# A change to a kernel

A Trainium2 kernel in raw Bass. Each change is traced through the code before it is run; then its result is given, and at the end why.

## The inputs

From the reference program:

~~~python
D_MODEL = 1024
BATCH = 1
SEQ = 512
DEPTH = 2
HEAD_DIM = 64
A_HEADS = 8
B_HEADS = 4
DILATED_CONFIGS = ((128, 1), (512, 4), (2048, 16))
MAX_WINDOW = 2048
Q_BLOCK = 128
A_WIDTH = A_HEADS * HEAD_DIM
B_QK_WIDTH = B_HEADS * 2 * HEAD_DIM
B_V_WIDTH = B_HEADS * 2 * HEAD_DIM
ATTN_IN = 3 * A_WIDTH + 2 * B_QK_WIDTH + B_V_WIDTH
ATTN_OUT = A_WIDTH + B_V_WIDTH
ATTN_SPLITS = (A_WIDTH, 2 * A_WIDTH, 3 * A_WIDTH, 3 * A_WIDTH + B_QK_WIDTH, 3 * A_WIDTH + 2 * B_QK_WIDTH)
LRU_WIDTH = D_MODEL
LRU_BLOCKS = 8
LRU_BLOCK_WIDTH = LRU_WIDTH // LRU_BLOCKS
LRU_C = 8.0
REC_CONV = 4
FFN_DIM = 3 * D_MODEL
FFN_CONV = 3
N_EVEN = (DEPTH + 1) // 2
N_ODD = DEPTH // 2
NORM_EPS = 1e-6
NEG_INF = -1e30
CHUNK = 64
A_HEADS_2 = 4
A_W = A_HEADS_2 * HEAD_DIM
A_LEFT_CHUNKS = 8
A_MAX_REL = 128
B_Q_LORA = 256
B_KV_LORA = 128
B_NOPE = 64
B_ROPE = 32
B_V = 64
ROPE_THETA = 10000.0
C_HEADS = 4
C_W = C_HEADS * HEAD_DIM
FORGET_BIAS_MEAN = 3.0
CONV_CH = 256
CONV_K = 31
N_BRANCH = 4
def setup_inputs(seed=0):
    out = dict(first_inputs(seed))
    for name, value in second_inputs(seed + 1).items():
        if name != "x":
            out[name + "_2"] = value
    return out
def setup_inputs(seed=0):
    import zlib
    import numpy as np
    out = dict(_drawn_inputs(seed))
    spreads = {}
    factors = {'a_q_norm': 8.0,
     'a_k_norm': 8.0,
     'b_q_norm': 3.624,
     'b_k_norm': 3.981,
     'b_sub_norm': 3.399,
     'b_lam_q1': 8.0,
     'rec_norm': 4.439,
     'rec_gate_a_b': 8.0,
     'rec_gate_x_b': 8.0,
     'ffn_conv_b': 4.51,
     'b_gate_2': 8.0,
     'rel_bias_2': 5.346,
     'g_q_lat_2': 8.0,
     'g_kv_lat_2': 8.0,
     'b_dw_2': 4.952,
     'g_conv_ln_2': 9.099,
     'b_conv_ln_2': 26.928,
     'b_forget_2': 34.472,
     'g_ffn_2': 2.755}
    for name, (base, spread) in spreads.items():
        noise = np.random.default_rng([zlib.crc32(name.encode()), seed]).standard_normal(out[name].shape)
        drawn = base * np.exp(spread * noise) if base else spread * noise
        out[name] = __import__('jax').numpy.asarray(drawn.astype(out[name].dtype))
    for name, factor in factors.items():
        out[name] = (out[name] * factor).astype(out[name].dtype)
    return out
~~~

## The kernel

This version passes the check below. Parts that the changes do not touch are left out, as marked.

~~~python
import math
from contextlib import ExitStack
import numpy as np
import concourse.bass as bass
from concourse import mybir
F32 = mybir.dt.float32
F32R = mybir.dt.float32r
I32 = mybir.dt.int32
ALU = mybir.AluOpType
ACT = mybir.ActivationFunctionType
P = 128
S = 512
# ... lines 13 to 24 left out
    def tick(self, *events, by=1):
        self.n += by
        for event in events:
            self.at[event] = self.n
        return self.sem, by
class Blank:
    def then_inc(self, sem, by):
        pass
    def wait_ge(self, sem, value):
        pass
# ... lines 35 to 41 left out
    def wait_ge(self, signal, event=None):
        value = signal.n if event is None else signal.at[event] if self.counted else signal.at.get(event, 0)
        if self.seen.get(signal, 0) < value:
            self.seen[signal] = value
            self.on.wait_ge(signal.sem, value)
# ... lines 47 to 88 left out
def program(nc, x_in, small_in, fixed_in, heads_in, rel_in, pos_in, out):
    lay, nsmall = small_layout()
    ctx = ExitStack()
    with ctx:
# ... lines 93 to 104 left out
        with nc.sbuf_tensor("att", [P, 32, S], F32) as att:
            pass
        hid = sb("hid", [P, 32, S], F32R)
# ... lines 108 to 114 left out
        tmp = sb("tmp", [P, 10, S])
# ... lines 116 to 122 left out
        banks = [ctx.enter_context(nc.psum_tensor(f"ps{i}", [P, S], F32)) for i in range(8)]
# ... lines 124 to 137 left out
        sp8, s1, s2, s3, s4 = (spb[:, i, :] for i in range(5))
# ... lines 139 to 158 left out
        low = signal("low")
# ... lines 160 to 165 left out
        taps = signal("taps")
        vec = signal("vec")
        step = signal("step")
# ... lines 169 to 171 left out
        def hi_lo(buf, k):
            return buf[:, 2 * k, :], buf[:, 2 * k + 1, :]
        xr = [hi_lo(xs, k) for k in range(8)]
# ... lines 175 to 190 left out
        def mat(name, layer, c0, kn=8, segs=None, lead=()):
            return [(name, (layer,) + lead, P * k, segs or [(c0, c0 + P)]) for k in range(kn)]
# ... lines 193 to 251 left out
        after = unit_steps(3)
# ... lines 253 to 255 left out
        for p, n, after in ((3, 3, unit_steps(4)), (4, 6, unit_steps(5)), (5, 10, vb_steps(0))):
# ... lines 257 to 264 left out
        after = unit_steps(7)
# ... lines 266 to 312 left out
        def first_slot(u):
            return [2 * u % 4, (2 * u + 1) % 4] if u < 4 else [u % 4]
        def blocks_of(u):
            return range(NB * u, NB * u + NB)
        tslots = [btab[:, 0, :], btab[:, 1, :], tmp[:, 8, :], tmp[:, 9, :]]
        def rel_table(k):
            return tmp[:, 1 + k, :]
        lat = [hi_lo(hid, 12 + n) for n in range(3)]
        uu = att[:, 22:24, :]
# ... lines 322 to 327 stand in the diff
            ring = {"banks": [5, 6, 7], "i": -1}
            def next_bank(key):
                ring["i"] = (ring["i"] + 1) % len(ring["banks"])
                bank_of[key] = ring["banks"][ring["i"]]
                return bank_of[key]
            def wait_bank(bank):
                if free[bank] is not None:
                    T.wait_ge(*free[bank])
            def linear(bank, group, specs, rhs, operand, k0=0, k1=None, between=None):
                k1 = len(specs) if k1 is None else k1
                for k in range(k0, k1):
                    key = (group, k)
                    if key not in place:
                        put(key, P, specs[k], (group, k0))
                    slab, at = place[key]
                    wh = w_hi[:, slab % NPAIR, at:at + P]
                    wl = w_lo[:, slab % NPAIR, at:at + P]
                    rh, rl = rhs[k]
                    T.wait_ge(w_low, slab)
                    operand(k)
                    if k == 0:
                        wait_bank(bank)
                    pe.matmul(banks[bank][:], wh, rh, start=(k == 0), stop=False)
                    pe.matmul(banks[bank][:], wh, rl, start=False, stop=False)
                    last = pe.matmul(banks[bank][:], wl, rh, start=False, stop=(k == len(specs) - 1))
                    done = ([group] if k == len(specs) - 1 else []) + ([("slab", slab)] if key in closes else [])
                    if done:
                        last.then_inc(*product.tick(*done))
                    if between:
                        between(k)
# ... lines 358 to 361 left out
            def x_chunk(m):
                return lambda k: T.wait_ge(low, ("x", m, k))
            def root(m):
                T.wait_ge(summed, (m, 7))
                T.wait_ge(ready, "ones")
                wait_bank(7)
                sum_over(7, ("root", m), one1024, [tmp[:, 0, :]])
                free[7] = (rooted, ("root", m))
            def root_by_token(m):
                T.wait_ge(inverse, ("root", m))
# ... lines 372 to 376 left out
            def values(group, specs, rhs, m, bank0):
                for k, spec in enumerate(specs):
# ... lines 379 to 386 left out
                    T.wait_ge(low, ("x", m, k))
# ... lines 388 to 442 left out
            def token_unit(key, j, bank, c0):
# ... lines 444 to 449 left out
                for k in range(4 * j, 4 * j + 4):
# ... lines 451 to 454 left out
                    T.wait_ge(low, ("x", 0, k))
# ... lines 456 to 503 left out
            def y_first(k):
                T.wait_ge(low, ("y", "first", k))
# ... lines 506 to 508 left out
            for what, a in steps0:
# ... lines 510 to 535 left out
                elif what == "submean":
# ... lines 537 to 540 left out
                    free[bk] = (rooted, ("sub", a))
                elif what == "out":
                    out_first(*a)
            for o in range(8):
                out_first(o, 0 if o == 6 else 7, 8)
                free[out_banks[o]] = (resid, ("attn", o))
            def square_sum(k):
                for c in [k - 1] if 0 < k < 7 else [6, 7] if k else []:
# ... lines 549 to 552 left out
                    t.then_inc(*mean.tick(*([("square", c)] + ([("root", 1)] if c == 7 else []))))
                if k == 7:
                    free[7] = (rooted, ("root", 1))
            def network(L, m):
                for part in range(2):
                    for c in range(12 * part, 12 * part + 12):
                        for half in range(2):
                            bank = (2 * c + half) % 6
                            first = c == 0 and half == 0
                            linear(bank, ("up", L, c, half), mat("ffn_w_up", L, P * (c + 24 * half)), xr, x_chunk(m),
                                   between=square_sum if first and m == 1 else None)
                            free[bank] = (taps, ("up", L, c, half))
                            if first and m != 1:
                                root(m)
                    for o in range(8):
                        bank = (0, 1, 2, 3)[o % 4]
                        linear(bank, ("down", L, part, o), mat("ffn_w_down", L, P * o, 24)[12 * part:12 * part + 12],
                               [hi_lo(hid, k) for k in range(12)],
# ... lines 571 to 607 stand in the diff
            network(1, 3)
            def hybrid(L):
                m = 4 + 2 * L
                va_segs = [(512, 768), (1696, 1952)]
                ring["i"] = -1
                at_slab["at"] = SLAB
                def plain(key, c0=0, segs=None):
                    bk = next_bank(key)
                    linear(bk, key, mat("w_in_2", L, c0, segs=segs), xr, x_chunk(m))
                    return bk
                def c_head(n, c0):
                    bk = plain(("c_head", L, n), c0)
                    free[bk] = (scaled, ("c_head", L, n))
                def gated(n, c):
                    b1, b2 = next_bank(("gate", L, n, c)), next_bank(("proj", L, n, c))
                    linear(b1, ("gate", L, n, c), mat("w_gate_2", L, 1024 * n + P * c), xr, x_chunk(m))
                    free[b1] = (act, ("gate", L, n, c))
                    linear(b2, ("proj", L, n, c), [("w_branch_2", (L, n), P * k, [(P * c, P * c + P)]) for k in range(2)],
                           [y[L, 2 * n], y[L, 2 * n + 1]], lambda k: T.wait_ge(low, ("y", L, 2 * n + k)))
                    free[b2] = (vec, ("gated", L, n, c))
                values(("va2", L), mat("w_in_2", L, 0, segs=va_segs), xr, m, 0)
                for b in range(NB):
                    free[b] = (moved if b % 2 else vec, ("va2", L, b))
                root(m)
                for what, a in steps2:
                    if what == "by_token":
                        root_by_token(m)
                    elif what == "latent":
                        bk = plain(("latent", L, a), (768, 896, 1024)[a])
                        free[bk] = (scaled, ("latent", L, a))
# ... lines 638 to 648 left out
                    elif what == "b_key":
# ... lines 650 to 653 left out
                        linear(bk, ("b_key", L, a), [("w_ukv_2", (L,), 0, [(128 * h, 128 * h + 64) for h in (2 * a, 2 * a + 1)])],
                               lat[2:3], lambda k: T.wait_ge(low, ("lat", L, 2)))
                        free[bk] = (vec, ("b_key", L, a))
                    elif what == "b_query":
                        q0 = 96 * a
                        bk = next_bank(("b_query", L, a))
                        linear(bk, ("b_query", L, a), [("w_uq_2", (L,), P * k, [(q0, q0 + 96), (q0 + 80, q0 + 96),
                                                                              (q0 + 64, q0 + 80)]) for k in range(2)],
                               lat[0:2], lambda k: T.wait_ge(low, ("lat", L, k)))
# ... lines 663 to 689 left out
                    elif what == "conv_mean":
                        T.wait_ge(taps, ("conv", L, 0, 30))
# ... lines 692 to 746 left out
                for o in range(8):
                    bank = (0, 1, 2, 3)[o % 4]
                    linear(bank, ("w_o", L, o), mat("w_o_2", L, P * o), [(hid[:, k, :], hid[:, 16 + k, :]) for k in range(8)],
                           lambda k: T.wait_ge(low, ("merged", L, k)))
                    free[bank] = (resid, ("w_o", L, o))
                for part in range(2):
# ... lines 753 to 758 left out
                    for o in range(8):
                        bank = (0, 1, 2, 3)[o % 4]
                        linear(bank, ("down2", L, part, o), mat("w_down_2", L, P * o, 32)[16 * part:16 * part + 16],
                               [hi_lo(hid, k) for k in range(16)],
                               lambda k: T.wait_ge(low, ("hid2", L, 16 * part + k)))
# ... lines 764 to 775 left out
            t.then_inc(*mean.tick(("root", 8)))
# ... lines 777 to 781 left out
        def scalar(A):
# ... lines 783 to 789 left out
            def weights(group, k0=0):
                for n in opens.get((group, k0), ()):
                    while high_done["n"] < min(n + NPAIR, NSLAB):
                        slab_high(high_done["n"])
                        high_done["n"] += 1
# ... lines 795 to 821 left out
            def root(m):
                A.wait_ge(mean, ("root", m))
                A.wait_ge(ready, "ones")
                if m > 1:
                    A.wait_ge(inverse, ("root", m - 1))
                ac.activation(tmp[:, 3, :], banks[7][:], ACT.Sqrt, bias=eps, scale=1.0).then_inc(*rooted.tick(("root", m)))
            def copy(dst, src, event, scale=1.0):
                ac.activation(dst, src, ACT.Copy, scale=scale).then_inc(*moved.tick(event))
            def take_high(dst, src, event):
                ac.activation(dst, src, ACT.Copy).then_inc(*high.tick(event))
# ... lines 832 to 865 left out
            def qk_root(p):
                A.wait_ge(vec, ("qk_mean", p))
                ac.activation(head_sum[p % 2], head_sum[p % 2], ACT.Sqrt).then_inc(*rooted.tick(("qk", p)))
# ... lines 869 to 880 left out
            ac.activation(le, banks[7][:, 0:2], ACT.Exp).then_inc(*act.tick("lam"))
            A.wait_ge(mean, "tokens")
            A.wait_ge(ready, "ones")
            ac.activation(rtok, banks[4][:, 0:NB], ACT.Sqrt, bias=eps, scale=1.0).then_inc(*rooted.tick("tokens"))
# ... lines 885 to 893 left out
            for what, a in steps0:
# ... lines 895 to 920 left out
                elif what == "submean":
                    A.wait_ge(mean, ("sub", a))
                    if a > 4:
                        A.wait_ge(low, ("y", "first", a - 1))
                    ac.activation(tmp[:, 2, :], banks[3][:], ACT.Sqrt, bias=eps,
                                  scale=1.0).then_inc(*rooted.tick(("sub", a)))
# ... lines 927 to 936 left out
            def softplus():
                A.wait_ge(vec, "softplus_in")
                ac.activation(s2, s2, ACT.Exp, scale=-1.0).then_inc(*act.tick("softplus"))
            def network(L, m):
                bc = lay["ffn_conv_b"][0] + 48 * L
                wc = lay["ffn_conv_w"][0] + 144 * L
                for part in range(2):
                    for c in range(12 * part, 12 * part + 12):
                        for half in range(2):
# ... lines 946 to 950 left out
                            if c >= 3:
                                A.wait_ge(low, ("hid", L, c - 3))
                            ac.activation(tmp[:, 4 + j % 6, :], banks[j % 6][:], ACT.Identity,
                                          bias=small[:, bc + ch:bc + ch + 1],
                                          scale=small[:, wc + 3 * ch + 2:wc + 3 * ch + 3]).then_inc(
                                *act.tick(("up", L, c, half)))
                        g = tmp[:, 4 + 2 * c % 6, :]
                        A.wait_ge(taps, ("up", L, c, 0))
                        ac.activation(g, g, ACT.Gelu_apprx_tanh).then_inc(*act.tick(("gelu", L, c)))
                        A.wait_ge(vec, ("hid", L, c))
                        if part:
                            A.wait_ge(product, ("down", L, 0, 7))
                        take_high(hi_lo(hid, c % 12)[0], g, ("hid", L, c))
# ... lines 964 to 975 left out
            def rec_gate(c):
                A.wait_ge(scaled, ("rec_g", c))
                ac.activation(att[:, c, :], banks[2 * (c % 2)][:], ACT.Gelu_apprx_tanh).then_inc(*act.tick(("rec_g", c)))
            def rec_in(c):
                A.wait_ge(scaled, ("rec_x", c))
                ac.activation(att[:, 8 + c, :], banks[2 * (c % 2) + 1][:], ACT.Identity, bias=col("rec_conv_b", c),
                              scale=col("rec_conv_w", 4 * c + 3)).then_inc(*act.tick(("rec_x", c)))
            def rec_high(c):
                A.wait_ge(taps, ("rec", c))
                take_high(hi_lo(hid, 8 + c % 2)[0], att[:, 8 + c, :], ("rec_x", c))
            def ring(c):
                return tuple(att[:, 20 + (3 * c + i) % 12, :] for i in range(3))
            def rec_1(c):
                e = ring(c)[0]
                A.wait_ge(product, ("rec_a", c))
                if c >= 4:
                    A.wait_ge(vec, ("rec_scan", c - 4))
                ac.activation(e, banks[4][:], ACT.Tanh, bias=hb[:, c:c + 1], scale=0.5).then_inc(*act.tick(("rec_a", c)))
                A.wait_ge(product, ("rec_i", c))
                ac.activation(banks[5][:], banks[5][:], ACT.Tanh, bias=hb[:, 8 + c:9 + c], scale=0.5).then_inc(
                    *act.tick(("rec_i", c)))
            def rec_t(c):
                e, t, gi = ring(c)
# ... lines 999 to 1065 stand in the diff
                if o:
                    square_chunk(3, o - 1)
            square_chunk(3, 7)
            network(1, 3)
            def hybrid(L):
                m = 4 + 2 * L
                def gated(n, c):
                    i = gate_seat[n, c]
                    weights(("gate", L, n, c))
                    weights(("proj", L, n, c))
# ... lines 1076 to 1078 left out
                    ac.activation(tmp[:, 6 + i % 2, :], banks[bank_of["gate", L, n, c]][:], ACT.Sigmoid,
                                  bias=col("b_gate", 32 * L + 8 * n + c)).then_inc(*act.tick(("gate", L, n, c)))
                weights(("va2", L))
                weights(("latent", L, 0))
                root(m)
                for what, a in steps2:
# ... lines 1085 to 1091 left out
                    elif what == "latent_norms":
                        for which in range(2):
                            A.wait_ge(mean, ("latent", L, which))
                            ac.activation(tmp[:, 4 + which, :], banks[bank_of["latent_norm", L, which]][:], ACT.Sqrt,
                                          bias=eps, scale=1.0).then_inc(*rooted.tick(("latent", L, which)))
                    elif what == "latent_parts":
                        for n in ((0, 1), (2,))[a]:
                            A.wait_ge(vec, ("lat", L, n))
                            take_high(lat[n][0], att[:, 8 + n, :], ("lat", L, n))
# ... lines 1101 to 1118 left out
                    elif what == "d_input":
                        c, half = a
                        weights(("d", L, c, half))
                        if half:
                            A.wait_ge(scaled, ("d", L, c))
                            ac.activation(tmp[:, 8 + c, :], banks[bank_of["d", L, c, 1]][:], ACT.Tanh, scale=0.5).then_inc(
# ... lines 1125 to 1135 left out
                    elif what == "conv_norm":
                        A.wait_ge(mean, ("conv_var", L))
                        ac.activation(tmp[:, 4, :], banks[0][:], ACT.Sqrt, bias=eps, scale=1.0).then_inc(
                            *rooted.tick(("conv", L)))
                    elif what == "conv_out":
                        for c in range(2):
                            A.wait_ge(vec, ("normed", L, c))
                            ac.activation(tmp[:, 8 + c, :], dcon[:, c, :], ACT.Silu, bias=col("b_conv_ln", 2 * L + c),
                                          scale=col("g_conv_ln", 2 * L + c)).then_inc(*act.tick(("silu", L, c)))
# ... lines 1145 to 1147 left out
                    elif what == "forget" and a == "f2":
                        A.wait_ge(vec, ("f1", L))
                        ac.activation(fgt[:, 2, :], fgt[:, 2, :], ACT.Exp, scale=-1.0).then_inc(*act.tick(("f2", L)))
                    elif what == "tap" and a[0] == 1 and a[1]:
# ... lines 1152 to 1156 left out
                        ac.activation(z, uu[:, c, 0:S - n], ACT.Copy, scale=col("w_dw", 62 * L + 31 * c + 30 - n)).then_inc(
# ... lines 1158 to 1195 left out
            A.wait_ge(mean, ("root", 8))
            ac.activation(rtok, banks[7][:, 0:NB], ACT.Sqrt, bias=eps, scale=1.0).then_inc(*rooted.tick(("root", 8)))
# ... lines 1198 to 1202 left out
        def vector(V):
            ve = V.on
            def chain(t):
                t.then_inc(*step.tick())
            def take_low(pair, src, event):
                V.wait_ge(high, event)
                ve.tensor_tensor(pair[1], src, pair[0].bitcast(F32), ALU.subtract).then_inc(*low.tick(event))
            def chunk(m, c):
# ... lines 1211 to 1220 left out
                if gname:
                    V.wait_ge(high, ("x", m, c))
                    ve.scalar_tensor_tensor(out=lo, in0=hT[:, c, :], scalar=col(gname, g0 + c), in1=hi.bitcast(F32),
                                            op0=ALU.mult, op1=ALU.subtract).then_inc(*low.tick(("x", m, c)))
                if c and m != 1 and (m, c) != (8, 7):
                    if mine:
                        V.wait_ge(step)
# ... lines 1228 to 1233 left out
                    ve.tensor_tensor(tmp[:, 0, :], tmp[:, 0, :], tmp[:, 1 + c % 2, :], ALU.add).then_inc(
                        *summed.tick((m, c)))
            def residuals(at, group, m, name=None):
                for o in range(8):
# ... lines 1238 to 1241 left out
                    ve.tensor_tensor(hT[:, o, :], banks[at[o]][:], hT[:, o, :], ALU.add).then_inc(
# ... lines 1243 to 1249 left out
            def root(m):
                V.wait_ge(rooted, ("root", m))
                ve.reciprocal(rt[:], tmp[:, 3, :]).then_inc(*inverse.tick(("root", m)))
            def scale(bank, group, m, event):
                V.wait_ge(product, group)
                V.wait_ge(inverse, ("root", m))
                ve.tensor_tensor(banks[bank][:], banks[bank][:], rt[:], ALU.mult).then_inc(*scaled.tick(event))
# ... lines 1257 to 1329 left out
            V.wait_ge(step)
            ve.tensor_scalar(lam, lam, 0.2, None, ALU.subtract).then_inc(*vec.tick("lam"))
            def qk(p, i, j):
# ... lines 1333 to 1337 left out
                ve.tensor_reduce(out=head_sum[p % 2][:, 8 * i:8 * i + 8], in_=tmp[:, 4 + i, :].rearrange("p (h e) -> p h e", e=64),
                                 op=ALU.add, axis=mybir.AxisListType.X).then_inc(*summed.tick(("qk", p, i)))
                if i:
# ... lines 1341 to 1343 left out
                    ve.scalar_tensor_tensor(out=s_, in0=s_, scalar=1.0 / 64, in1=etok.unsqueeze(2).to_broadcast([P, NB, 4]),
                                            op0=ALU.mult, op1=ALU.add).then_inc(*vec.tick(("qk_mean", p)))
            def qk_norm(p):
# ... lines 1347 to 1349 left out
                V.wait_ge(step)
# ... lines 1351 to 1365 left out
            ve.tensor_scalar(etok, banks[4][:, 0:NB], EPS, EPS, ALU.add, ALU.mult).then_inc(*vec.tick("etok"))
# ... lines 1367 to 1376 left out
            for what, a in steps0:
# ... lines 1378 to 1405 left out
                elif what == "subnorm":
                    b = tmp[:, 2, :]
                    chain(ve.reciprocal(b[:, 256:S], b[:, 256:S]))
                    V.wait_ge(step)
# ... lines 1410 to 1414 left out
            def log1p_exp_neg(dst, e_in, x2, r):
                chain(ve.tensor_scalar(r, e_in, 2.0, None, ALU.add))
                V.wait_ge(step)
                chain(ve.reciprocal(r, r))
                V.wait_ge(step)
                chain(ve.tensor_tensor(r, e_in, r, ALU.mult))
                V.wait_ge(step)
                chain(ve.tensor_tensor(x2, r, r, ALU.mult))
                V.wait_ge(step)
                chain(ve.tensor_scalar(dst, x2, LOG1P[8], None, ALU.mult))
                for k in range(7, 0, -1):
                    V.wait_ge(step)
                    chain(ve.scalar_tensor_tensor(out=dst, in0=dst, scalar=LOG1P[k], in1=x2, op0=ALU.add, op1=ALU.mult))
                V.wait_ge(step)
                chain(ve.scalar_tensor_tensor(out=dst, in0=dst, scalar=LOG1P[0], in1=r, op0=ALU.add, op1=ALU.mult))
                V.wait_ge(step)
            def softplus():
# ... lines 1432 to 1434 left out
                V.wait_ge(step)
                ve.tensor_tensor(s2, apar, s1, ALU.max).then_inc(*vec.tick("softplus_in"))
# ... lines 1437 to 1439 left out
                V.wait_ge(step)
                ga0, gx0 = lay["rec_gate_a_b"][0], lay["rec_gate_x_b"][0]
                chain(ve.tensor_scalar(sp8, sp8, 2.0, None, ALU.mult))
                V.wait_ge(step)
# ... lines 1444 to 1446 left out
            def angles():
# ... lines 1448 to 1452 left out
                V.wait_ge(step)
                chain(ve.tensor_scalar(ang, kk, ropec[r64, 0:1], None, ALU.mult))
                V.wait_ge(step)
                chain(ve.tensor_scalar(kk, ang, 1.0 / (2 * math.pi), ropec[r64, 1:2], ALU.mult, ALU.add))
                V.wait_ge(step)
                chain(ve.tensor_scalar(kk, kk, 12582912.0, None, ALU.add))
                V.wait_ge(step)
# ... lines 1460 to 1464 left out
                for cc in (c1, c2, c3):
                    V.wait_ge(step)
                    chain(ve.scalar_tensor_tensor(out=ang, in0=kk, scalar=-cc, in1=ang, op0=ALU.mult, op1=ALU.add))
                V.wait_ge(step)
                chain(ve.tensor_scalar(ang, ang, ropec[r64, 2:3], 3.1415925, ALU.add, ALU.min))
                V.wait_ge(step)
                ve.tensor_scalar(ang, ang, -3.1415925, None, ALU.max).then_inc(*vec.tick("angles"))
            def network(L, m):
                wc = lay["ffn_conv_w"][0] + 144 * L
                for part in range(2):
                    for c in range(12 * part, 12 * part + 12):
                        for half in range(2):
                            ch, j = c + 24 * half, 2 * c + half
                            if c == 0 and half == 0:
                                root(m)
                            scale(j % 6, ("up", L, c, half), m, ("up", L, c, half))
                            b, ps = tmp[:, 4 + j % 6, :], banks[j % 6]
                            V.wait_ge(act, ("up", L, c, half))
                            chain(ve.scalar_tensor_tensor(
                                out=b[:, 1:S], in0=ps[:, 0:S - 1], scalar=small[:, wc + 3 * ch + 1:wc + 3 * ch + 2],
                                in1=b[:, 1:S], op0=ALU.mult, op1=ALU.add))
                            V.wait_ge(step)
                            ve.scalar_tensor_tensor(
                                out=b[:, 2:S], in0=ps[:, 0:S - 2], scalar=small[:, wc + 3 * ch:wc + 3 * ch + 1],
                                in1=b[:, 2:S], op0=ALU.mult, op1=ALU.add).then_inc(*taps.tick(("up", L, c, half)))
                        g, v = tmp[:, 4 + 2 * c % 6, :], tmp[:, 4 + (2 * c + 1) % 6, :]
                        V.wait_ge(act, ("gelu", L, c))
                        V.wait_ge(taps, ("up", L, c, 1))
                        ve.tensor_tensor(g, g, v, ALU.mult).then_inc(*vec.tick(("hid", L, c)))
                        take_low(hi_lo(hid, c % 12), g, ("hid", L, c))
                    if L == 0 and part == 0:
                        softplus()
                    if L == 1 and part == 0:
# ... lines 1498 to 1507 stand in the diff
                                                  in1=xc[:, n:S], op0=ALU.mult, op1=ALU.add))
# ... lines 1509 to 1519 stand in the diff
                V.wait_ge(act, ("rec_i", c))
# ... lines 1521 to 1572 stand in the diff
                m = 4 + 2 * L
                def c_head(n):
                    V.wait_ge(product, ("c_head", L, n))
                    V.wait_ge(inverse, ("root", m))
                    ve.scalar_tensor_tensor(out=att[:, n, :], in0=banks[bank_of["c_head", L, n]][:],
                                            scalar=-0.125 if n % 4 < 2 else 1.0, in1=rt[:], op0=ALU.mult,
                                            op1=ALU.mult).then_inc(*scaled.tick(("c_head", L, n)))
                def rotate(bank, dst, i):
                    a, b = tmp[64:96, 4 + 2 * (i % 2), :], tmp[64:96, 5 + 2 * (i % 2), :]
                    V.wait_ge(act, "rope")
                    ve.tensor_tensor(a, banks[bank][96:128, :], rp[96:128, :], ALU.mult)
                    chain(ve.tensor_tensor(b, banks[bank][64:96, :], rp[64:96, :], ALU.mult))
                    V.wait_ge(step)
                    return ve.tensor_tensor(dst, a, b, ALU.add)
                def gated(n, c):
                    g, acc = tmp[:, 6 + gate_seat[n, c] % 2, :], att[:, 8 + c, :]
                    scale(bank_of["gate", L, n, c], ("gate", L, n, c), m, ("gate", L, n, c))
# ... lines 1590 to 1592 left out
                    if n:
# ... lines 1594 to 1596 left out
                        ve.tensor_tensor(acc, acc, g, ALU.add).then_inc(*vec.tick(("gated_sum", L, n, c)))
                    else:
                        t.then_inc(*vec.tick(("gated", L, n, c), ("gated_sum", L, n, c)))
                root(m)
# ... lines 1601 to 1604 left out
                for what, a in steps2:
# ... lines 1606 to 1609 left out
                    elif what == "latent":
                        V.wait_ge(product, ("latent", L, a))
                        V.wait_ge(inverse, ("root", m))
                        ve.tensor_tensor(att[:, 8 + a, :], banks[bank_of["latent", L, a]][:], rt[:], ALU.mult).then_inc(
                            *scaled.tick(("latent", L, a)))
                    elif what == "latent_parts":
# ... lines 1616 to 1620 left out
                        V.wait_ge(step)
# ... lines 1622 to 1627 left out
                    elif what == "rope":
# ... lines 1629 to 1631 left out
                        ve.tensor_scalar(fx, banks[bk][0:4, :], b_forget, None, ALU.add).then_inc(*vec.tick(("forget", L)))
# ... lines 1633 to 1646 left out
                    elif what == "d_input":
                        c, half = a
                        if half:
# ... lines 1650 to 1652 left out
                            ve.scalar_tensor_tensor(out=uu[:, c, :], in0=tmp[:, 8 + c, :], scalar=1.0,
                                                    in1=banks[bank_of["d", L, c, 0]][:], op0=ALU.add, op1=ALU.mult).then_inc(
# ... lines 1655 to 1669 left out
                    elif what == "conv_norm":
# ... lines 1671 to 1673 left out
                        for c in range(2):
                            V.wait_ge(step)
# ... lines 1676 to 1680 left out
                    elif what == "forget":
# ... lines 1682 to 1687 left out
                        elif a == "f1":
                            V.wait_ge(step)
# ... lines 1690 to 1696 left out
                        elif a == "sums":
# ... lines 1698 to 1700 left out
                            V.wait_ge(step)
                            chain(ve.tensor_copy(sums[0], b))
                            V.wait_ge(step)
                            ve.tensor_tensor(sums[1], b, sums[0].bitcast(F32), ALU.subtract).then_inc(*vec.tick(("sums", L)))
                    elif what == "tap":
                        c, n = a
                        w = col("w_dw", 62 * L + 31 * c + 30 - n)
                        if n == 0:
                            V.wait_ge(vec, ("u", L, c))
                            V.wait_ge(product, ("b_values", L, 1))
                            ve.tensor_scalar(dcon[:, c, :], uu[:, c, :], w, col("b_dw", 2 * L + c), ALU.mult, ALU.add).then_inc(
                                *taps.tick(("conv", L, c, 0)))
                        elif c == 0:
                            V.wait_ge(taps, ("conv", L, 0, n - 1))
                            ve.scalar_tensor_tensor(out=dcon[:, 0, n:S], in0=uu[:, 0, 0:S - n], scalar=w, in1=dcon[:, 0, n:S],
                                                    op0=ALU.mult, op1=ALU.add).then_inc(*taps.tick(("conv", L, 0, n)))
                    elif what == "score":
                        u = a // NB
                        if u < 2:
                            if a % NB == 0:
                                for k in range(2):
# ... lines 1722 to 1724 left out
                                    ve.scalar_tensor_tensor(out=rel_table(k), in0=tslots[k][:, ::-1], scalar=-1.0,
                                                            in1=m_chunk, op0=ALU.mult, op1=ALU.add).then_inc(
# ... lines 1727 to 1743 left out
                for part in range(2):
                    for c in range(16 * part, 16 * part + 16):
# ... lines 1746 to 1749 left out
                        V.wait_ge(inverse, ("root", m))
                        if c >= 6:
                            V.wait_ge(low, ("hid2", L, c - 6))
# ... lines 1753 to 1759 left out
            V.wait_ge(rooted, ("root", 8))
            chain(ve.reciprocal(rtok, rtok))
            V.wait_ge(step)
            V.wait_ge(inverse, ("root", 7))
# ... lines 1764 to 1770 left out
        def gpsimd(G):
# ... lines 1772 to 1777 left out
            def weights(group, k0=0):
                for n in opens.get((group, k0), ()):
                    while low_done["n"] < min(n + NPAIR, NSLAB):
                        slab_low(low_done["n"])
                        low_done["n"] += 1
            def through(group):
                while low_done["n"] < min(place[group, 0][0] + NPAIR, NSLAB):
                    slab_low(low_done["n"])
                    low_done["n"] += 1
            def rec_3(c):
                q = tmp[:, 4 + c % 4, :]
                G.wait_ge(vec, ("rec_scan", c))
                G.wait_ge(act, ("rec_g", c))
                gp.tensor_tensor(q, att[:, 8 + c, :], att[:, c, :], ALU.mult).then_inc(*pool.tick(("rec_h", c)))
            def rec_4(c):
                q = tmp[:, 4 + c % 4, :]
                G.wait_ge(high, ("rec_y", c))
                gp.tensor_tensor(hid[:, 8 + c, :], q, hid[:, c, :].bitcast(F32), ALU.subtract).then_inc(
# ... lines 1796 to 1833 stand in the diff
                for what, a in steps2:
                    if what == "latent":
                        weights(("latent", L, a))
                    elif what == "d_input":
                        weights(("d", L) + a)
                    elif what == "rope":
                        weights(("rope", L))
                    elif what == "b_values":
                        weights(("b_values", L))
                    elif what in ("b_key", "b_query", "c_head"):
# ... lines 1844 to 1847 left out
                    elif what == "tap" and a[0] == 1 and a[1]:
# ... lines 1849 to 1852 left out
                        else:
                            G.wait_ge(taps, ("conv", L, 1, 0))
                        gp.tensor_tensor(dcon[:, 1, n:S], dcon[:, 1, n:S], att[:, 30 + n % 2, 0:S - n], ALU.add).then_inc(
# ... lines 1856 to 1859 left out
        def sync(Y):
# ... lines 1861 to 1866 left out
            def until(group, k0=0):
                if (group, k0) in opens:
# ... lines 1869 to 2017 left out
    weights = np.zeros((NSLAB, P, SLAB), np.float32)
    for i, at, width, (name, lead, k0, segs) in pieces:
# ... lines 2020 to 2031 left out
~~~

## The check

Each version is built for the chip and then run in the instruction-level simulator with its race detector on. The run must end, and the outputs must be finite and agree with the reference within bounds. A version can fail by a data race, a semaphore race, a deadlock, NaN or inf, wrong values, a read of memory that it has not written, or a refusal by the build. The simulator fills memory that was never written with NaN and refuses most reads of bytes that still belong to an earlier tile.

## Change 1, to the kernel above

~~~diff
--- before.py
+++ after.py
@@ -322,6 +322,7 @@
         sums = [tmp[0:4, 5, :].bitcast(F32R), tmp[0:4, 4, :].bitcast(F32R)]
         dcon = att[:, 28:30, :]
         rows = scratch.rearrange("h (p c) -> (h p) c", c=16)
+        rec_order = (0, 1, 3, 4, 5, 2)
         def tensor(T):
             pe = T.on
             free = [None] * 8
@@ -571,37 +572,43 @@
                                lambda k: T.wait_ge(low, ("hid", L, 12 * part + k)))
                         free[bank] = (resid, ("down", L, part, o))
             network(0, 1)
-            def rec_0(c):
-                bg, bx = 2 * (c % 2), 2 * (c % 2) + 1
-                linear(bg, ("rec_g", c), mat("rec_w_in", 0, P * c), xr, x_chunk(2))
-                free[bg] = (act, ("rec_g", c))
-                if c == 0:
-                    root(2)
-                linear(bx, ("rec_x", c), mat("rec_w_in", 0, 1024 + P * c), xr, x_chunk(2))
-                free[bx] = (taps, ("rec", c))
+            def rec_x(c):
+                bank = 2 * (c % 2) + 1
+                linear(bank, ("rec_x", c), mat("rec_w_in", 0, 1024 + P * c), xr, x_chunk(2))
+                free[bank] = (taps, ("rec", c))
+            def rec_g(c):
+                bank = 2 * (c % 2)
+                linear(bank, ("rec_g", c), mat("rec_w_in", 0, P * c), xr, x_chunk(2))
+                free[bank] = (act, ("rec_g", c))
             def rec_1(c):
                 pair = hi_lo(hid, 8 + c % 2)
                 for bank, name, gate in ((4, "rec_a", "rec_gate_a_w"), (5, "rec_i", "rec_gate_x_w")):
                     linear(bank, (name, c), [(gate, (0, c), 0, [(0, P)])], [pair], lambda k: T.wait_ge(low, ("rec_x", c)))
                 free[4], free[5] = (act, ("rec_a", c)), (vec, ("rec_g", c))
+            def y_rec(k):
+                if k < 6:
+                    T.wait_ge(pool, ("rec_y", k))
+                else:
+                    T.wait_ge(low, ("rec_y", k))
             def rec_out(o, k0, k1):
                 linear(o, ("rec_out", o), mat("rec_w_out", 0, P * o),
-                       [(hid[:, c, :], hid[:, 8 + c, :]) for c in range(8)],
-                       lambda k: T.wait_ge(pool, ("rec_y", k)), k0, k1)
+                       [(hid[:, c, :], hid[:, 8 + c, :]) for c in range(8)], y_rec, k0, k1)
             for c in range(8):
-                rec_0(c)
-                if c:
+                rec_x(c)
+                if c == 0:
+                    root(2)
+                else:
                     rec_1(c - 1)
-            for o in range(2):
-                rec_out(o, 0, 3)
-            rec_1(7)
-            for o in range(2, 6):
-                rec_out(o, 0, 3)
-            for k in range(3, 6):
-                for o in range(6):
+                rec_g(c)
+            for c in (6, 7):
+                free[c] = (low, ("rec_y", c))
+            for o in rec_order:
+                rec_out(o, 0, 4)
+                if o == 0:
+                    rec_1(7)
+            for k in (4, 5):
+                for o in rec_order:
                     rec_out(o, k, k + 1)
-            for c in (6, 7):
-                free[c] = (vec, ("rec_scan", c))
             for o in range(8):
                 rec_out(o, 6 if o < 6 else 0, 8)
                 free[o] = (resid, ("rec", o))
@@ -999,67 +1006,75 @@
                 A.wait_ge(vec, "softplus")
                 A.wait_ge(act, ("rec_a", c))
                 ac.activation(t, e, ACT.Tanh, bias=sp8[:, c:c + 1], scale=sp8[:, c:c + 1]).then_inc(*act.tick(("rec_t", c)))
-            def rec_2(tiles):
-                for c in tiles:
-                    e = ring(c)[0]
-                    A.wait_ge(act, ("rec_t", c))
-                    ac.activation(e, e, ACT.Exp, bias=s1[:, c:c + 1], scale=s1[:, c:c + 1]).then_inc(*act.tick(("rec_e", c)))
-                for c in tiles:
-                    if c >= 2:
-                        A.wait_ge(vec, ("rec_v" if c < 6 else "rec_scan", c - 2))
-                    ac.activation(banks[6 + c % 2][:], ring(c)[1], ACT.Sqrt, scale=0.25).then_inc(*act.tick(("rec_u", c)))
+            def rec_exp(c):
+                e = ring(c)[0]
+                A.wait_ge(act, ("rec_t", c))
+                ac.activation(e, e, ACT.Exp, bias=s1[:, c:c + 1], scale=s1[:, c:c + 1]).then_inc(*act.tick(("rec_e", c)))
+            def rec_root(c):
+                if c >= 2:
+                    A.wait_ge(vec, ("rec_scan", c - 2))
+                ac.activation(banks[6 + c % 2][:], ring(c)[1], ACT.Sqrt, scale=0.25).then_inc(*act.tick(("rec_u", c)))
             def rec_4(c):
-                A.wait_ge(pool, ("rec_h", c))
-                take_high(hid[:, c, :], tmp[:, 4 + c % 4, :], ("rec_y", c))
-            roots_of = {3: (0, 1), 5: (2, 3), 7: (4, 5)}
+                if c < 6:
+                    A.wait_ge(pool, ("rec_h", c))
+                    take_high(hid[:, c, :], tmp[:, 4 + c % 4, :], ("rec_y", c))
+                else:
+                    A.wait_ge(vec, ("rec_h", c))
+                    take_high(hid[:, c, :], banks[c][:], ("rec_y", c))
             def rec_decay(c):
                 t = ring(c)[1]
                 A.wait_ge(vec, ("rec_1e", c))
                 ac.activation(t, t, ACT.Identity, bias=ones[:, 3, 0:1], scale=-1.0).then_inc(*act.tick(("rec_decay", c)))
             for c in range(8):
-                weights(("rec_g", c))
+                batch = (c - 3, c - 2) if c in (3, 5, 7) else ()
+                if c == 7 or c in (2, 4, 6):
+                    rec_gate(c - 1)
+                for b in batch:
+                    rec_exp(b)
+                weights(("rec_x", c))
                 if c == 0:
                     root(2)
-                rec_2(roots_of.get(c, ()))
-                if c >= 5:
-                    rec_4(c - 5)
-                weights(("rec_x", c))
-                if c < 7:
-                    rec_gate(c)
+                for b in batch:
+                    rec_root(b)
+                if c in (1, 3, 5):
+                    rec_gate(c - 1)
+                if c in (4, 6):
+                    rec_4(c - 4)
                 if c:
                     weights(("rec_a", c - 1))
                     weights(("rec_i", c - 1))
                 rec_in(c)
-                if c == 7:
-                    rec_gate(7)
                 if c:
                     rec_1(c - 1)
-                if 0 < c < 7:
                     rec_t(c - 1)
                 rec_high(c)
-            rec_t(6)
-            rec_decay(4)
-            rec_4(3)
-            for o in range(2):
-                weights(("rec_out", o))
+                weights(("rec_g", c))
+                if c in (4, 6):
+                    rec_4(c - 3)
+            rec_exp(6)
+            weights(("rec_out", 0))
             weights(("rec_a", 7))
             weights(("rec_i", 7))
             rec_1(7)
+            weights(("rec_out", 1))
             rec_t(7)
-            rec_2((6, 7))
+            rec_exp(7)
+            weights(("rec_out", 3))
+            rec_4(4)
+            rec_root(6)
+            rec_root(7)
             rec_decay(6)
-            rec_4(4)
-            for o in range(2, 6):
-                weights(("rec_out", o))
+            rec_decay(7)
+            weights(("rec_out", 4))
+            rec_gate(7)
+            weights(("rec_out", 5))
             rec_4(5)
-            rec_decay(7)
-            for o in range(6):
-                weights(("rec_out", o), 3)
+            weights(("rec_out", 2))
             rec_4(6)
-            for o in range(6):
+            for o in rec_order:
                 weights(("rec_out", o), 4)
             rec_4(7)
-            for o in range(6):
+            for o in rec_order:
                 weights(("rec_out", o), 5)
             for o in range(8):
                 weights(("rec_out", o), 6 if o < 6 else 0)
@@ -1498,10 +1513,8 @@
                         angles()
                     residuals((0, 1, 2, 3) * 2, ("down", L, part), m + 1 if part else None)
             network(0, 1)
-            def rec_0(c):
-                bx = 2 * (c % 2) + 1
-                xc, ps = att[:, 8 + c, :], banks[bx]
-                scale(bx, ("rec_x", c), 2, ("rec_x", c))
+            def rec_taps(c):
+                xc, ps = att[:, 8 + c, :], banks[2 * (c % 2) + 1]
                 V.wait_ge(act, ("rec_x", c))
                 for n in (1, 2):
                     chain(ve.scalar_tensor_tensor(out=xc[:, n:S], in0=ps[:, 0:S - n], scalar=col("rec_conv_w", 4 * c + 3 - n),
@@ -1509,11 +1522,10 @@
                     V.wait_ge(step)
                 ve.scalar_tensor_tensor(out=xc[:, 3:S], in0=ps[:, 0:S - 3], scalar=col("rec_conv_w", 4 * c),
                                         in1=xc[:, 3:S], op0=ALU.mult, op1=ALU.add).then_inc(*taps.tick(("rec", c)))
+            def rec_low(c):
                 if c >= 2:
                     V.wait_ge(product, ("rec_i", c - 2))
-                if c == 7:
-                    rec_1(6)
-                take_low(hi_lo(hid, 8 + c % 2), xc, ("rec_x", c))
+                take_low(hi_lo(hid, 8 + c % 2), att[:, 8 + c, :], ("rec_x", c))
             def ring(c):
                 return tuple(att[:, 20 + (3 * c + i) % 12, :] for i in range(3))
             def rec_1(c):
@@ -1521,52 +1533,62 @@
                 V.wait_ge(taps, ("rec", c))
                 ve.scalar_tensor_tensor(out=ring(c)[2], in0=banks[5][:], scalar=1.0, in1=att[:, 8 + c, :], op0=ALU.add,
                                         op1=ALU.mult).then_inc(*vec.tick(("rec_g", c)))
+            def rec_2(c):
+                e, t, gi = ring(c)
+                V.wait_ge(act, ("rec_e", c))
+                ve.scalar_tensor_tensor(out=t, in0=e, scalar=1.0, in1=t, op0=ALU.add, op1=ALU.mult).then_inc(
+                    *vec.tick(("rec_1e", c)))
             def rec_3(c):
-                e, t, gi = ring(c)
-                V.wait_ge(act, ("rec_u", c))
-                V.wait_ge(vec, ("rec_g", c))
-                ve.tensor_tensor(gi, gi, banks[6 + c % 2][:], ALU.mult).then_inc(*vec.tick(("rec_v", c)))
-                chain(ve.scalar_tensor_tensor(out=t, in0=e, scalar=1.0, in1=t, op0=ALU.add, op1=ALU.mult))
-                V.wait_ge(vec, ("rec_v", c))
-                ve.scalar_tensor_tensor(out=gi, in0=e, scalar=1.0, in1=gi, op0=ALU.add, op1=ALU.mult).then_inc(
-                    *vec.tick(("rec_w", c)))
-                V.wait_ge(step)
-                chain(ve.tensor_scalar(t, t, -1.0, 1.0, ALU.mult, ALU.add))
-                V.wait_ge(vec, ("rec_w", c))
-                V.wait_ge(step)
-                ve.tensor_tensor_scan(att[:, 8 + c, :], t, gi, 0.0, ALU.mult, ALU.add).then_inc(*vec.tick(("rec_scan", c)))
-            def rec_last(c):
                 e, t, gi = ring(c)
                 u = banks[6 + c % 2][:]
                 V.wait_ge(act, ("rec_u", c))
-                ve.scalar_tensor_tensor(out=t, in0=e, scalar=1.0, in1=t, op0=ALU.add, op1=ALU.mult).then_inc(
-                    *vec.tick(("rec_1e", c)))
                 V.wait_ge(vec, ("rec_g", c))
                 ve.tensor_tensor(u, gi, u, ALU.mult).then_inc(*vec.tick(("rec_v", c)))
+                if c < 6:
+                    V.wait_ge(vec, ("rec_1e", c))
+                    ve.tensor_scalar(t, t, -1.0, 1.0, ALU.mult, ALU.add).then_inc(*vec.tick(("rec_decay", c)))
                 V.wait_ge(vec, ("rec_v", c))
                 ve.scalar_tensor_tensor(out=u, in0=e, scalar=1.0, in1=u, op0=ALU.add, op1=ALU.mult).then_inc(
                     *vec.tick(("rec_w", c)))
-                if c == 5:
-                    V.wait_ge(vec, ("rec_1e", c))
-                    ve.tensor_scalar(t, t, -1.0, 1.0, ALU.mult, ALU.add).then_inc(*vec.tick(("rec_decay", c)))
+                if c < 6:
                     V.wait_ge(vec, ("rec_decay", c))
                 else:
                     V.wait_ge(act, ("rec_decay", c))
                 V.wait_ge(vec, ("rec_w", c))
-                ve.tensor_tensor_scan(att[:, 8 + c, :], t, u, 0.0, ALU.mult, ALU.add).then_inc(*vec.tick(("rec_scan", c)))
+                ve.tensor_tensor_scan(att[:, 8 + c, :] if c < 6 else u, t, u, 0.0, ALU.mult, ALU.add).then_inc(
+                    *vec.tick(("rec_scan", c)))
+            def rec_y(c):
+                V.wait_ge(vec, ("rec_scan", c))
+                V.wait_ge(act, ("rec_g", c))
+                ve.tensor_tensor(banks[c][:], banks[c][:], att[:, c, :], ALU.mult).then_inc(*vec.tick(("rec_h", c)))
+            def rec_y_low(c):
+                take_low((hid[:, c, :], hid[:, 8 + c, :]), banks[c][:], ("rec_y", c))
+            root(2)
             for c in range(8):
-                if c == 0:
-                    root(2)
-                if c >= 4:
-                    rec_3(c - 4)
+                if c in (4, 6):
+                    rec_2(c - 3)
+                    rec_3(c - 3)
+                scale(2 * (c % 2) + 1, ("rec_x", c), 2, ("rec_x", c))
+                if c in (3, 5, 7):
+                    rec_2(c - 3)
+                rec_taps(c)
+                if c:
+                    rec_1(c - 1)
+                rec_low(c)
+                if c in (3, 5, 7):
+                    rec_3(c - 3)
                 scale(2 * (c % 2), ("rec_g", c), 2, ("rec_g", c))
-                rec_0(c)
-                if 0 < c < 7:
-                    rec_1(c - 1)
-            rec_last(4)
+            rec_2(5)
             rec_1(7)
-            for c in range(5, 8):
-                rec_last(c)
+            rec_3(5)
+            rec_2(6)
+            rec_2(7)
+            rec_3(6)
+            rec_y(6)
+            rec_3(7)
+            rec_y(7)
+            rec_y_low(6)
+            rec_y_low(7)
             residuals(range(8), ("rec_out",), 3, ("rec",))
             network(1, 3)
             def hybrid(L):
@@ -1796,38 +1818,36 @@
                     *pool.tick(("rec_y", c)))
             G.wait_ge(w_low, 0)
             low_done["n"] += 1
-            through(("rec_g", 0))
+            through(("rec_x", 0))
             for c in range(8):
-                weights(("rec_g", c))
-                if c >= 5:
-                    rec_4(c - 5)
-                if c >= 4:
+                if c in (4, 6):
                     rec_3(c - 4)
                 weights(("rec_x", c))
+                if c in (4, 6):
+                    rec_4(c - 4)
                 if c:
                     weights(("rec_a", c - 1))
                     weights(("rec_i", c - 1))
-            rec_4(3)
-            rec_3(4)
-            for o in range(2):
-                weights(("rec_out", o))
+                if c in (4, 6):
+                    rec_3(c - 3)
+                weights(("rec_g", c))
+                if c in (4, 6):
+                    rec_4(c - 3)
+            weights(("rec_out", 0))
             weights(("rec_a", 7))
             weights(("rec_i", 7))
+            rec_3(4)
+            weights(("rec_out", 1))
+            weights(("rec_out", 3))
             rec_4(4)
+            weights(("rec_out", 4))
             rec_3(5)
-            for o in range(2, 6):
-                weights(("rec_out", o))
+            weights(("rec_out", 5))
             rec_4(5)
-            rec_3(6)
-            for o in range(6):
-                weights(("rec_out", o), 3)
-            rec_4(6)
-            rec_3(7)
-            for o in range(6):
-                weights(("rec_out", o), 4)
-            rec_4(7)
-            for o in range(6):
-                weights(("rec_out", o), 5)
+            weights(("rec_out", 2))
+            for k in (4, 5):
+                for o in rec_order:
+                    weights(("rec_out", o), k)
             for L in range(2):
                 through(("va2", L))
                 weights(("va2", L))
~~~

### Trace

1. Hunks in diff order.
   - `rec_order = (0, 1, 3, 4, 5, 2)` is added.
   - Tensor: `rec_x` (banks 1, 3) now precedes `rec_g` (banks 0, 2). `rec_out` follows `rec_order` with k 0..3, then 4, 5; the last pass, k 6..7 for o < 6, stays in `range(8)` order. Banks 6 and 7 are freed by `(low, ("rec_y", c))`, and `y_rec` picks pool or low.
   - Scalar: `rec_2` splits into `rec_exp` and `rec_root`. `rec_4` for c = 6, 7 reads a bank. The loop and tail are reordered.
   - Vector: `rec_0` splits into scale, `rec_taps` and `rec_low`. `rec_3`/`rec_last` become `rec_2` (overwrites t) and `rec_3` (u, decay, scan). `rec_y` and `rec_y_low` are new.
   - Gpsimd: `rec_3`/`rec_4` run only for c = 0..5, and the weights calls are reordered.

2. Tensor bank hand-offs. Could `rec_out(4)` or `rec_out(5)` pick up a stale entry? `free[4], free[5]` are set inside `rec_1(7)`, issued right after `rec_out(0, 0, 4)` and before o = 4, 5. Bank 0 waits `(act, ("rec_g", 6))`, bank 1 waits taps 6, bank 3 waits taps 7. Bank 2 comes last and waits `(act, ("rec_g", 7))`, which scalar issues as `rec_gate(7)` before its `weights(("rec_out", 2))`. Banks 6 and 7 wait the low copy. That copy waits `high ("rec_y", c)`, so both readers of the bank have finished.

3. Could `rec_out(0, 0, 4)` deadlock against `rec_1(7)`? It needs pool `rec_y` 0..3. Pool `rec_3(3)` and `rec_4(3)` run at c = 6, and scan 3 is issued by vector at the start of c = 6. None of these needs `rec_1(7)`, so the chain runs forward.

4. Weight order. The first tensor uses are rec_x c, rec_a/rec_i c-1, rec_g c, then rec_out 0, rec_a 7, rec_i 7, rec_out 1, 3, 4, 5, 2. Scalar and gpsimd call `weights` in that order, and `through(("rec_x", 0))` matches the new first group. The sync loop and `opens` are left out, so nothing is concluded about them.

5. Gates. `rec_gate(c - 1)` runs at c = 1, 3, 5 after the roots and at c = 2, 4, 6, 7 at the top, with 7 in the tail. Each of 0..7 occurs once. `rec_gate(1)` at c = 2 waits `scaled ("rec_g", 1)`, which vector issues at the end of c = 1. That closes.

6. Legality of the new PSUM operands.
   - `ve.tensor_tensor(banks[c][:], banks[c][:], att[:, c, :], ALU.mult)` has one PSUM input.
   - `take_low(..., banks[c][:], ...)` has one PSUM input beside hid.
   - The scan for c = 6, 7 reads t from SBUF and u from PSUM and writes u as fp32.

   The Trainium skill's PSUM page allows VectorE at most one PSUM tensor input and asks for 4-byte writes. Both rules hold, and no gpsimd instruction receives a bank.

7. What does each engine do with `t = ring(c)[1]`? Scalar `rec_t(c)` writes the Tanh. Then `rec_exp(c)` rewrites e and ticks `("rec_e", c)`. Then `rec_root(c)` reads it: `ac.activation(banks[6 + c % 2][:], ring(c)[1], ACT.Sqrt, scale=0.25)`, ticking `("rec_u", c)`. The vector side of `rec_2` is:
   `V.wait_ge(act, ("rec_e", c))`
   `ve.scalar_tensor_tensor(out=t, in0=e, scalar=1.0, in1=t, ...)`
   The removed `rec_last` and old `rec_3` both waited `V.wait_ge(act, ("rec_u", c))` before that overwrite. Does something else still order Sqrt's read before the write?

8. Trip c = 3 by hand.
   - Scalar: `rec_exp(0)`, `rec_exp(1)`, `weights(("rec_x", 3))`, `rec_root(0)`, `rec_root(1)`, `rec_gate(2)`, weights, `rec_in(3)`. The act ticks run e0, e1, u0, u1, g2, x3.
   - Vector: `scale(3, ("rec_x", 3), ...)`, `rec_2(0)`, `rec_taps(3)`, `rec_1(2)`, `rec_low(3)`, `rec_3(0)`.

   Before `rec_2(0)` vector has waited on product rec_x 3 and the inverse. That product needs bank 3, freed by taps 1, and weights whose high part scalar converts before `rec_root(0)`. Neither depends on u0. Vector's printed act waits up to c = 2 concern earlier ticks such as x2. `rec_2(0)` therefore waits act up to e0, two ticks short of u0.

9. The reverse direction: could scalar's `rec_root(0)` be held until after the write? Its only guard is `if c >= 2`, waiting on scan c-2, so for c = 0 there is none. ScalarE and VectorE are independent engines. The read of t by Sqrt and the write of t by `rec_2(0)` are unordered either way. An ordering by chance of timing is not a semaphore.

10. Which other indices are covered? `rec_2(1)` runs at c = 4, after `rec_taps(3)` waited `act ("rec_x", 3)`. That tick follows u1, so index 1 is ordered, and likewise 3 (after taps 5) and 5 (after taps 7). `rec_2(2)` at c = 5 and `rec_2(4)` at c = 7 sit before their `rec_taps`, so they have the same hole as index 0.

11. The tail. Scalar: `rec_exp(6)`, ..., `rec_exp(7)`, ..., `rec_4(4)`, `rec_root(6)`, `rec_root(7)`. Vector: `rec_3(5)`, `rec_2(6)`, `rec_2(7)`, `rec_3(6)`. Vector last saw u5 and then waits only e6 and e7, so both overwrites may precede the Sqrt reads. Here scalar also converts weights and waits pool h4 between e7 and u6, so the window is wide. If the write lands first, u becomes half the root of (1+e)t instead of t, a finite wrong value.

12. Remaining places. `rec_root(c)` waits scan c-2 before refilling its bank, so the PSUM reuse by index holds; root 6 and 7 wait scans 4 and 5. `rec_decay(6)` waits `vec ("rec_1e", 6)` and comes after both roots in scalar order. The final `rec_4(6)` waits `vec ("rec_h", 6)`, and `rec_y_low` waits high, so the bank reads are ordered.

13. Weighing. No deadlock or illegal operand was found in the printed lines. The lost wait on `rec_u` before the in-place update of t leaves a write against a ScalarE read unordered for c = 0, 2, 4, 6 and 7. The first is met at c = 3. A race detector should report it before any output comparison; wrong values would be the later consequence. The forecast is a data race on the ring's t tile in `att`.

Verdict before the run: it fails with a data race (chance of passing: 4 in 100).

### Result

The version failed with a data race.

~~~text
RaceCondition: Single-core race (core 0)
WRITE(att) without proper synchronization with prior op READ(att) which is Activation instruction #427, but this WRITE is only synchronized with Activation instructions through #424.
Prior Instruction I-2061 : ACT Activation out=[dt.float32@ps6_set:[[512, 128], [1, 512]]] in=[dt.float32@att_set+10752:[[16384, 128], [1, 512]], 0, 0.25, 0] func=ActivationFunctionType.Sqrt  update:S[act]++1
Current Instruction I-6036 : DVE TensorScalarPtr wait:S[act]>=86 out=[dt.float32@att_set+10752:[[16384, 128], [1, 512]]] in=[dt.float32@att_set+10240:[[16384, 128], [1, 512]], 1, dt.float32@att_set+10752:[[16384, 128], [1, 512]]] op0=AluOpType.add reverse0=False op1=AluOpType.mult reverse1=False apply_transpose=False is_tensor_scalar_addr=False is_scalar_tensor_tensor=True is_tensor_tensor_scan=False negate_second_output=False  update:S[vec]++1
~~~

## Trying a fix

Step 7 asks, and steps 8 and 9 establish, this fault. I-2061 is `rec_root(0)`'s Sqrt, Activation #427, reading `att` at 10752. I-6036 is `rec_2(0)`'s write, covered only through #424. Steps 10 and 11 name indices 2, 4, 6 and 7, mended by the same line.

~~~diff
--- before.py
+++ after.py
@@ -1536,5 +1536,5 @@
             def rec_2(c):
                 e, t, gi = ring(c)
-                V.wait_ge(act, ("rec_e", c))
+                V.wait_ge(act, ("rec_u", c))
                 ve.scalar_tensor_tensor(out=t, in0=e, scalar=1.0, in1=t, op0=ALU.add, op1=ALU.mult).then_inc(
                     *vec.tick(("rec_1e", c)))
~~~

Sqrt's tick follows the Exp tick of the same index on `act`, so the stronger wait covers both. The new risk is a deadlock: `rec_root(c)` needs scan c-2, which vector issues before each `rec_2(c)`, including scans 4 and 5 before the tail's `rec_2(6)` and `rec_2(7)`. `rec_decay` follows both tail roots. No cycle appears in the printed lines; a second race or an ordering fault in the left-out weight conversion remains possible. Chance of passing: 85 in 100.

The patched version passed the check.

The run confirms that the wait on `("rec_u", c)` clears the reported race and that the simulator meets no deadlock; the patched version was not run on a chip. The patch cures the fault, with no more order than the in-place write needs. For c = 0, 2, 4, 6 and 7 it gives up the overlap of `rec_2(c)` with ScalarE's work before `("rec_u", c)`; for c = 1, 3 and 5 an earlier wait already covered that tick. It makes `rec_3`'s own wait on `("rec_u", c)` redundant.

## Why change 1 failed

A write must be synchronized with a prior read on another engine, as the message states. Before the change the removed `rec_3` and `rec_last` waited on `("rec_u", c)` ahead of the overwrite, which protected the tile.

A chip would be at risk too. The Trainium skill's architecture overview says engines run in parallel and synchronize only through semaphores. If the write came first, Sqrt would read (1+e)t (not run).

The trace in hindsight. Steps 7 to 9 decided it.

Step 11 is false in "Vector last saw u5 and then waits only e6 and e7". `rec_3(5)` does wait u5, but `rec_1(7)` has already waited `("rec_i", 7)`, a later tick that scalar issues after e6. The gap to u6 and u7 remains, so the finding stands.

Step 10's holes at c = 2 and 4 and step 11's at c = 6 and 7 are not shown by the message. The patched version closes them with the same changed wait. Step 4 left the sync loop and `opens` open. The passing run settles them for the simulator only.

To carry over. When a write to a tile is moved earlier, or the wait ahead of it is changed, check that its own wait or an earlier one covers every other engine's last read of the overwritten bytes, not just the event that produced its new operand.
